# A change to a kernel

A Trainium2 kernel in raw Bass. Each change is traced through the code before it is run; then its result is given, and at the end why.

## The inputs

From the reference program:

~~~python
D_MODEL = 1024
BATCH = 1
SEQ = 512
DEPTH = 2
GRID_W = 64
CTX_LEN = 256
MLA_HEADS = 8
MLA_NOPE = 64
MLA_ROPE = 32
MLA_V = 64
MLA_QK = MLA_NOPE + MLA_ROPE
MLA_WIDTH = MLA_HEADS * MLA_V
Q_RANK = 256
KV_RANK = 128
SC_WIDTH = 256
SC_K = 3
CF_WIDTH = 256
CF_K = 31
D_MIX = MLA_WIDTH + SC_WIDTH + CF_WIDTH
IN_SPLITS = (Q_RANK, KV_RANK, MLA_ROPE, MLA_WIDTH, SC_WIDTH, SC_WIDTH, SC_WIDTH, SC_WIDTH, 2 * CF_WIDTH, CF_WIDTH)
D_IN = Q_RANK + KV_RANK + MLA_ROPE + MLA_WIDTH + 4 * SC_WIDTH + 3 * CF_WIDTH
ROPE_THETA = 10000.0
Q_BLOCK = 128
EPS = 1e-6
LN_EPS = 1e-5
DEPTH_2 = 1
HEAD_DIM = 64
N_HEADS_DIL = 8
N_HEADS_FOX = 8
D_DIL = N_HEADS_DIL * HEAD_DIM
D_FOX = N_HEADS_FOX * HEAD_DIM
D_MIX_2 = D_DIL + D_FOX
D_IN_2 = 3 * D_DIL + 3 * D_FOX + N_HEADS_FOX
DILATED_BRANCHES = ((128, 1), (512, 4), (2048, 16))
SEG = 128
BLOCK_Q = 128
N_BUCKETS = 32
MAX_DISTANCE = 2048
N_GROUPS = 4
EXPERTS_PER_GROUP = 8
N_EXPERTS = N_GROUPS * EXPERTS_PER_GROUP
D_EXPERT = 256
def setup_inputs(seed=0):
    out = dict(first_inputs(seed))
    for name, value in second_inputs(seed + 1).items():
        if name != "x":
            out[name + "_2"] = value
    return out
def setup_inputs(seed=0):
    import zlib
    import numpy as np
    out = dict(_drawn_inputs(seed))
    spreads = {}
    factors = {'q_norm_w': 8.0,
     'kv_norm_w': 5.466,
     'q_head_norm_w': 8.0,
     'k_head_norm_w': 8.0,
     'cf_conv_b': 3.1,
     'cf_ln_w': 4.962,
     'cf_ln_b': 4.354,
     'cf_pw_b': 3.43,
     'out_norm_dil_2': 4.054,
     'out_norm_fox_2': 3.52,
     'ffn_norm_2': 3.076,
     'b_router_group_2': 8.0,
     'b_router_expert_2': 8.0,
     'final_norm_2': 2.739}
    for name, (base, spread) in spreads.items():
        noise = np.random.default_rng([zlib.crc32(name.encode()), seed]).standard_normal(out[name].shape)
        drawn = base * np.exp(spread * noise) if base else spread * noise
        out[name] = __import__('jax').numpy.asarray(drawn.astype(out[name].dtype))
    for name, factor in factors.items():
        out[name] = (out[name] * factor).astype(out[name].dtype)
    return out
~~~

## The kernel

This version passes the check below. Parts that the changes do not touch are left out, as marked.

~~~python
from contextlib import ExitStack
import numpy as np
import concourse.bass as bass
from concourse import mybir
F32 = mybir.dt.float32
U32 = mybir.dt.uint32
I32 = mybir.dt.int32
ACT = mybir.ActivationFunctionType
ALU = mybir.AluOpType
AX = mybir.AxisListType.X
P = 128
D = 1024
# ... lines 13 to 17 left out
LAYER = {0: 0, 1: 0, 2: 1, 3: 1}
FULL = (0, 1, 3)
# ... lines 20 to 26 left out
CF_K, SC_K = 31, 3
# ... lines 28 to 36 left out
ROWS = [("norm_w", 8), ("b_mod", 24), ("q_norm_w", 2), ("kv_norm_w", 1), ("sc_conv_w", 6),
# ... lines 38 to 41 left out
    at, out = 0, {}
# ... lines 43 to 46 left out
ROW, NROW = row_starts(ROWS)
ROWB, NROWB = row_starts(ROWS2)
class Event:
    def __init__(self, sem, counts):
        self.sem, self.counts = sem, counts
    def through(self, i):
        return sum(n for k, n in self.counts.items() if k <= i)
    def at(self, i, j):
        return self.through(i - 1) + j + 1
# ... lines 56 to 73 left out
def attention_turns(tiles, heads, lag):
    jobs = tiles * heads
# ... lines 76 to 83 left out
def build(nc, a, out):
    with ExitStack() as ctx:
# ... lines 86 to 92 left out
        RH = sb("RH", [P, 8, 512])
        RY = sb("RY", [P, 8, 512])
        RK = sb("RK", [P, 6144])
        RM = sb("RM", [P, 10240])
        RING = sb("RING", [P, 3, 4096])
        WS = sb("WS", [P, 3072])
        TMP = sb("TMP", [P, 2, 512])
        GB = sb("GB", [P, D])
# ... lines 101 to 103 left out
        CST = sb("CST", [P, 6 * P + 160])
        COL = sb("COL", [P, 2, NROW])
# ... lines 106 to 110 left out
        SMALL = sb("SMALL", [P, 96])
# ... lines 112 to 117 left out
        PS = ctx.enter_context(nc.psum_tensor("PS", [P, 8, 512], F32))
        IDENT, FLIP, BEFORE, TRI, ONES = (CST[:, n * P:(n + 1) * P] for n in range(5))
        COS, SIN, IOTA = CST[:, 640:704], CST[:, 704:768], CST[:, 768:800]
        MEAN = CST[:, 800:928]
# ... lines 122 to 125 left out
        epsc, lneps = SMALL[:, 68:69], SMALL[:, 69:70]
        HALF = SMALL[:, 72:80]
        DEN = sb("DEN", [P, 2, 16])
        RDEN = sb("RDEN", [P, 16])
        NMX2 = sb("NMX2", [P, 4])
        OSS = sb("OSS", [P, 4])
        HT, YT = RH, RY
        XN = RY[:, :, :].rearrange("p a b -> p (a b)").rearrange("p (t d) -> p t d", t=4)
        RHf = RH[:, :, :].rearrange("p a b -> p (a b)")
        KT = RK[:, :].rearrange("p (h s) -> p h s", h=8)
        GA = RM[:, 0:2048].rearrange("p (t c) -> p t c", t=4)
        U = RM[:, 2048:3712].rearrange("p (t c) -> p t c", t=4)
        V = RM[:, 3712:6784].rearrange("p (t c) -> p t c", t=6)
# ... lines 139 to 144 stand in the diff
        PT = [WS[:, 1536 + 768 * n:1536 + 768 * n + 768].rearrange("p (j q) -> p j q", j=6) for n in range(2)]
        SQR = WS[:, 2048:3072]
        MR = [GB[0:2, 512 * n:512 * n + 512] for n in range(2)]
        DG = WS[:, 0:1024].rearrange("p (k c) -> p k c", k=8)
        TMPf = TMP[:, :, :].rearrange("p a b -> p (a b)")
        QA, KA, VA = (RK[:, 2048 * n:2048 * n + 2048].rearrange("p (m t) -> p m t", m=4) for n in range(3))
        QF, KF, VF = (RM[:, 2048 * n:2048 * n + 2048].rearrange("p (m t) -> p m t", m=4) for n in range(3))
        CB = RM[:, 6144:10240].rearrange("p (h t) -> p h t", h=8)
        BD, TG = RH, RY
        SP2 = [WS[:, 512 * n:512 * n + 512] for n in range(3)]
# ... lines 155 to 180 left out
        nt = TILES
# ... lines 182 to 184 left out
        jobs = {i: 8 * nt[i] for i in FULL}
        LAG = 5
        turns = {i: attention_turns(nt[i], 8, LAG) for i in FULL}
        turn = {(i,) + k: n for i in FULL for n, k in enumerate(turns[i])}
# ... lines 189 to 198 left out
        slot_used = sem("weights_used")
        p_mr, a_mr, p_mod, v_mod = (sem("modulation_rows"), sem("modulation_rows_copied"), sem("modulation_turned"),
# ... lines 201 to 229 left out
        a_e = event("probs_ready", jobs)
        p_t = event("probs_turned", {i: len(turns[i]) for i in FULL})
        a_t = event("turned_copied", {i: len(turns[i]) for i in FULL})
        p_pv = event("values_summed", jobs)
        v_ao = event("attention_gated", {i: nt[i] for i in FULL})
        v_z = event("conv_done", full)
        p_mu = event("conv_mean", full)
        v_zc = event("conv_centred", full)
        a_zs = event("conv_squares", full)
        p_var = event("conv_variance", full)
        a_rs = event("conv_scale", full)
        v_zn = event("conv_normed", full)
        a_z2 = event("conv_activated", full)
        p_pw = event("pointwise_summed", {i: 2 for i in FULL})
        v_y = event("conv_branch_ready", {i: 2 for i in FULL})
        v_dg = event("gate_diagonal", full)
        p_gb = event("gate_rows", {i: 2 for i in FULL})
        a_gb = event("gate_rows_copied", {i: 2 for i in FULL})
# ... lines 248 to 279 left out
        use = {k: n for n, k in enumerate(plan)}
# ... lines 281 to 311 left out
        def _(sp):
# ... lines 313 to 348 left out
            for n in range(3, NW):
# ... lines 350 to 353 left out
                if plan[n] == ("in_low", 2, 0):
                    sp.wait_ge(p_qk.sem, p_qk.through(1))
                    sp.wait_ge(p_pw.sem, p_pw.through(1))
                    load_layer_weights(1)
                if plan[n] == ("in2", 4, 3):
                    sp.wait_ge(d_rr, 16)
                    sp.wait_ge(p_xt.sem, p_xt.through(4))
# ... lines 361 to 372 left out
            def load_gate_up(e, b, done):
                sp.dma_start(GU[b][:, :, 0:DE], wg[:, bass.ds(e * KC, KC), :]).then_inc(done, 16)
                sp.dma_start(GU[b][:, :, DE:2 * DE], wu[:, bass.ds(e * KC, KC), :]).then_inc(done, 16)
            def load_down(e, b, done):
                sp.dma_start(DN[b], wd[:, bass.ds(e * 2, 2), :]).then_inc(done, 16)
# ... lines 378 to 382 left out
            sp.dma_start(GB[:, :], bass.AP(a["final_norm_2"].tensor, 0, [[0, P], [1, D]])).then_inc(d_fw, 16)
            sp.wait_ge(v_xn.sem, v_xn.through(5))
# ... lines 385 to 418 left out
        def _(g):
            chain = [0]
            def link(ins):
                chain[0] += 1
                ins.then_inc(g_ch, 1)
                g.wait_ge(g_ch, chain[0])
# ... lines 425 to 429 left out
            g.memset(lneps, LN_EPS).then_inc(s_misc, 1)
            def root(dst, src, done, eps=True):
# ... lines 432 to 435 left out
                g.tensor_tensor(dst, src, HALF[:, 0:w], ALU.pow).then_inc(done, 1)
# ... lines 437 to 448 left out
            def finish_heads(i, n, m, t):
                if i in (1, 3):
# ... lines 451 to 461 left out
                    g.tensor_tensor(free(q, [QK, HEADS], [1, 16], off=NOPE + 16), half(TMP[:, 0, 0:256], 16), half(TMP[:, 0, 256:512], 0),
                                    ALU.add).then_inc(g_fin.sem, 1)
# ... lines 464 to 497 left out
            def gather(e, b, ix_sem, ix_val, done):
# ... lines 499 to 501 left out
                g.indirect_dma_start(XG[b], None, xn_d, bass.IndirectOffsetOnAxis(ap=IDX[:, b:b + 1], axis=0)).then_inc(done, 16)
# ... lines 503 to 528 left out
        def _(act):
            chain = [0]
            def link(ins):
                chain[0] += 1
                ins.then_inc(a_ch, 1)
                act.wait_ge(a_ch, chain[0])
            A = act.activation
            act.wait_ge(s_misc, 5)
            for n, (dst, rows) in enumerate(((COLB[:, :], NROWB), (COL[:, 0, :], NROW), (COL[:, 1, :], NROW))):
                act.wait_ge(p_col, n + 1)
                A(dst, PS[:, n, 0:rows], ACT.Copy).then_inc(a_col, 1)
                if n == 0:
                    act.wait_ge(a_col, 1)
                    A(SC2[:, :, 0], COLB[:, 0:8], ACT.Silu)
                    A(SC2[:, :, 1], COLB[:, 8:16], ACT.Silu).then_inc(a_sc, 1)
                if n == 1:
                    act.wait_ge(p_rr, 1)
                    A(RR[:, 0:512], PS[0:8, 4, :], ACT.Copy).then_inc(a_rr, 1)
                    A(RR[:, 512:640], PS[0:8, 5, 0:128], ACT.Copy).then_inc(a_rr, 1)
            def mod_rows(layer, n, bank):
# ... lines 549 to 552 left out
                A(MR[n % 2], PS[0:2, bank, :], ACT.Copy).then_inc(a_mr, 1)
            for n in range(6):
                mod_rows(0, n, 6 + n % 2)
            def row_scale(i):
# ... lines 557 to 559 left out
                for t in range(nt[i]):
# ... lines 561 to 564 left out
                    A(SQR, X[:, X_AT[i] + t, :], ACT.Square, scale=D ** -0.5, accum_out=ss[:, t:t + 1]).then_inc(a_ms.sem, 1)
            def hidden(i):
                T = nt[i] * P
                if i in (0, 2):
                    act.wait_ge(v_mod, 6 if i == 0 else 12)
                for k in range(8):
                    act.wait_ge(p_xt.sem, p_xt.at(i, k))
                    src, dst = PS[:, 2 + k % 2, 0:T], HT[:, k, 0:T]
                    if i < 4:
                        s = 0 if i in (1, 3) else 1
                        A(dst, src, ACT.Identity, scale=AMOD[:, LAYER[i], k, s:s + 1], bias=mod_col(i, 0, k)).then_inc(a_ht.sem, 1)
                    else:
                        c = ROWB["attn_norm_2" if i == 4 else "ffn_norm_2"] + k
                        A(dst, src, ACT.Copy, scale=COLB[:, c:c + 1]).then_inc(a_ht.sem, 1)
            def projections(i):
                T = nt[i] * P
                if i > 0:
                    act.wait_ge(g_kr.sem, g_kr.through(i - 1))
                    act.wait_ge(v_un.sem, v_un.through(i - 1))
                if i == 3:
                    act.wait_ge(v_ss.sem, v_ss.through(2))
# ... lines 586 to 591 left out
                for t in range(nt[i]):
                    act.wait_ge(p_u.sem, p_u.at(i, t))
                    A(U[:, t, 0:width], PS[:, t % 2, 0:width], ACT.Copy).then_inc(a_u.sem, 1)
# ... lines 595 to 602 left out
                for t in range(nt[i]):
                    act.wait_ge(p_u.sem, p_u.at(i, j))
                    A(GA[:, t, :], PS[:, j % 2, :], ACT.Silu).then_inc(a_u.sem, 1)
                    j += 1
                tmp = 0
                for c in range(14):
                    act.wait_ge(p_u.sem, p_u.at(i, j))
                    src = PS[:, j % 2, 0:T]
                    if c in (4, 5, 6, 7, 10, 11):
# ... lines 612 to 614 left out
                        A(TMP[:, tmp % 2, 0:T], src, f).then_inc(a_u.sem, 1)
                        tmp += 1
                    elif c < 2:
                        A(SCP[:, c, 1:1 + T], src, ACT.Copy).then_inc(a_u.sem, 1)
                    elif c < 4:
                        A(YT[:, 4 + c - 2, 0:T], src, ACT.Copy).then_inc(a_u.sem, 1)
                    elif c < 10:
                        A(CFP[:, c - 8, 15:15 + T], src, ACT.Copy).then_inc(a_u.sem, 1)
                    else:
                        A(YT[:, 6 + c - 12, 0:T], src, ACT.Silu).then_inc(a_u.sem, 1)
                    j += 1
            def low_rank(i):
                T = nt[i] * P
                chunks = (0, 1, 2) if i in FULL else (2,)
                for n, c in enumerate(chunks):
                    act.wait_ge(p_ct.sem, p_ct.at(i, n))
                    col = ROW["q_norm_w"] + c
                    A(YT[:, c, 0:T], PS[:, 4 + n % 2, 0:T], ACT.Copy, scale=COL[:, LAYER[i], col:col + 1]).then_inc(a_ct.sem, 1)
            def heads(i):
                kinds = [(m, t) for t in range(nt[i]) for m in ((0, 1) if i in FULL else (1,))]
                N = len(kinds)
                for n in range(N + 2):
                    if n < N:
# ... lines 638 to 642 left out
                        if m == 0:
                            A(free(QKB[n % 3], [384, 2], [1, 384]), PS[:, b:b + 2, 0:384], ACT.Copy).then_inc(a_raw.sem, 1)
                        else:
                            ps = free(PS[:, b, :], [P, HEADS], [1, 64])
                            A(free(QKB[n % 3], [QK, HEADS], [1, NOPE]), ps, ACT.Copy)
                            kt = t + (2 if i in (1, 3) else 0)
                            A(free(V[:, kt, :], [64, HEADS], [1, 64]), free(PS[:, b, :], [P, HEADS], [1, 64], off=64), ACT.Copy).then_inc(a_raw.sem, 1)
# ... lines 650 to 653 left out
                        A(SQ, QKB[n % 3], ACT.Square, scale=QK ** -0.5).then_inc(a_sq.sem, 1)
                    if 2 <= n:
                        k = n - 2
                        m, t = kinds[k]
                        act.wait_ge(p_qt.sem, p_qt.at(i, k))
                        src = free(PS[0:QK, 4, :], [P, HEADS], [1, P])
                        if m == 0:
                            A(free(RHf[0:QK, :], [512, HEADS], [1, P], off=t * P), src, ACT.Copy, scale=SM1).then_inc(a_qt.sem, 1)
                        else:
                            off = (t + (2 if i in (1, 3) else 0)) * P
                            A(KT[0:QK, :, off:off + P], src, ACT.Copy).then_inc(a_qt.sem, 1)
            def attention(i):
# ... lines 666 to 671 stand in the diff
                        if n >= 2:
                            act.wait_ge(p_t.sem, p_t.at(i, turn[(i, "T", n - 2)]))
                        if h == 0 and q >= 2:
                            act.wait_ge(v_ao.sem, v_ao.at(i, q - 2))
                        src = free(PS[:, 2 * (n % 2), :], [1, nk])
                        A(PR[n % 2][:, 0:nk], src, ACT.Exp, bias=nmx[:, n % 4:n % 4 + 1], accum_out=DEN[:, q % 2, h:h + 1]).then_inc(a_e.sem, 1)
                    if 2 <= n <= N + 1:
                        k = n - 2
                        act.wait_ge(p_t.sem, p_t.at(i, turn[(i, "T", k)]))
# ... lines 681 to 710 stand in the diff
                projections(i)
                low_rank(i)
# ... lines 713 to 719 stand in the diff
            fx, fe = WS[0:8, 0:512], WS[0:8, 512:1024]
            for g6 in range(6):
                for m in range(4):
                    act.wait_ge(p_w, w + 1)
                    dst = (QA, KA, VA, QF, KF, VF)[g6][:, m, :]
                    A(dst, PS[:, w % 2, :], ACT.Copy, scale=SM2 if g6 in (0, 3) else 1.0).then_inc(a_w, 1)
                    w += 1
                if g6 == 4:
                    act.wait_ge(p_fp, 1)
                    act.wait_ge(d_wf, 32)
                    A(fx, PS[0:8, 2, :], ACT.Identity, bias=RM[0:8, 6208:6209]).then_inc(a_fx, 1)
                if g6 == 5:
                    act.wait_ge(v_fx, 1)
                    link(A(fe, fe, ACT.Exp, scale=-1.0))
                    A(fe, fe, ACT.Ln, bias=1.0).then_inc(a_fx, 1)
            for n in range(16):
                act.wait_ge(p_w, w + 1)
                dst = BD[:, n, :] if n < 8 else CB[:, n - 8, :]
                A(dst, PS[:, w % 2, :], ACT.Copy).then_inc(a_w, 1)
                w += 1
            for n in range(64 + 10):
                if n < 64:
# ... lines 742 to 747 left out
                    A(s, s, ACT.Exp, scale=-1.0, bias=NMX2[:, n % 4:n % 4 + 1], accum_out=DEN[:, q % 2, h:h + 1]).then_inc(a_e2, 1)
                if 2 <= n <= 65:
# ... lines 750 to 754 left out
                    A(PT2[k % 3][:, 0:nj, :], free(PS[:, 4 + k % 2, :], [P, nj], [1, P]), ACT.Copy).then_inc(a_t2, 1)
                q, r = divmod(n - 16 - 4, 16)
                if r == 0 and 0 <= q < 4:
                    act.wait_ge(v_o1, 2 * q + 2)
                    for m in range(2):
                        last = A(GB[:, 512 * m:512 * m + 512], TMP[:, m, :], ACT.Square, scale=512 ** -0.5, accum_out=OSS[:, m:m + 1])
# ... lines 761 to 763 left out
            for t in range(4):
                act.wait_ge(v_lg, t + 1)
                e = RM[:, 9600 + 64 * t:9664 + 64 * t]
                A(e[:, 0:4], RM[:, 8064 + 64 * t:8068 + 64 * t], ACT.Exp, bias=e[:, 8:9], accum_out=e[:, 9:10])
                A(e[:, 10:11], e[:, 11:12], ACT.Exp).then_inc(a_lg, 1)
            def half_tile(e, b):
                act.wait_ge(m_gu, e + 1)
                A(SG[b], PS[:, b, 0:DE], ACT.Silu).then_inc(m_sg, 1)
            def copies(e, b):
                act.wait_ge(m_ht, e + 1)
                A(HET[b], free(PS[:, 6, :], [P, 2], [1, P]), ACT.Copy).then_inc(m_hc, 1)
            def rows(e, b):
                act.wait_ge(m_dn, 2 * e + 1)
                A(YO[b][:, 0:512], PS[:, 2, :], ACT.Copy).then_inc(m_ya, 1)
# ... lines 778 to 803 left out
            with act.If(spilled > 0):
                with act.Fori(0, SPILL) as t:
                    act.wait_ge(o_gu, t + 1)
                    A(SG[0], PS[:, 0, 0:DE], ACT.Silu).then_inc(o_sg, 1)
                    act.wait_ge(o_ht, t + 1)
                    A(HET[0], free(PS[:, 6, :], [P, 2], [1, P]), ACT.Copy).then_inc(o_hc, 1)
                    act.wait_ge(o_dn, t + 1)
                    act.wait_ge(m_st[0], 16 * (NE // 2))
                    A(free(YO[0], [1, 1024]), free(PS[:, 2, :], [1, 1024]), ACT.Copy).then_inc(o_ya, 1)
                    act.wait_ge(o_ya, t + 1)
                    act.dma_start(y_d[bass.ds(t * CAP + NE * CAP, CAP), :], YO[0]).then_inc(o_st, 16)
            for t in range(4):
                act.wait_ge(v_g, 2 * t + 2)
                A(XN[:, t, :], X[:, 2 + t, :], ACT.Square, scale=D ** -0.5, accum_out=ss[:, t:t + 1]).then_inc(a_fm, 1)
# ... lines 818 to 821 left out
        def _(v):
            chain = [0]
            def link(ins):
                chain[0] += 1
                ins.then_inc(v_ch, 1)
                v.wait_ge(v_ch, chain[0])
            def modulation(layer, n, bank):
                done = 6 * layer + n + 1
                v.wait_ge(p_mod, done)
# ... lines 831 to 839 left out
                last.then_inc(v_mod, 1)
                v.wait_ge(v_mod, done)
            def norm_rows(i):
                if i in (1, 2, 4, 5):
                    v.wait_ge(p_o.sem, p_o.through({1: 0, 2: 1, 4: 3, 5: 4}[i]))
                if i == 3:
                    v.wait_ge(p_qk.sem, p_qk.through(2))
                for t in range(nt[i]):
                    v.wait_ge(g_rs.sem, g_rs.at(i, t))
                    v.tensor_scalar(XN[:, t, :], X[:, X_AT[i] + t, :], rs[:, t:t + 1], None, ALU.mult).then_inc(v_xn.sem, 1)
            def projections(i):
                T = nt[i] * P
                q = Q_RANK if i in FULL else 0
                for t in range(nt[i]):
# ... lines 854 to 856 left out
                    v.tensor_scalar(U[:, t, q:q + KV_RANK], U[:, t, q:q + KV_RANK], urs[:, 2 * t + 1:2 * t + 2], None,
                                    ALU.mult).then_inc(v_un.sem, 1)
                if i not in FULL:
                    return
                for tmp, c in enumerate((4, 5, 6, 7, 10, 11)):
# ... lines 862 to 864 left out
                    v.tensor_tensor(dst, dst, TMP[:, tmp % 2, 0:T], ALU.mult).then_inc(v_f.sem, 1)
            def heads(i):
                N = units[i]
                kinds = [(m, t) for t in range(nt[i]) for m in ((0, 1) if i in FULL else (1,))]
                for n in range(N + 1):
                    if n < N:
# ... lines 871 to 875 left out
                        v.tensor_scalar(h, h, EPS, None, ALU.add).then_inc(v_ss.sem, 1)
                    if n >= 1:
# ... lines 878 to 880 left out
                        for h in range(HEADS):
                            row = QKB[k % 3][:, h * QK:(h + 1) * QK]
                            r = hrs[:, 8 * (k % 2) + h:8 * (k % 2) + h + 1]
                            last = v.scalar_tensor_tensor(row, row, r, HW[:, LAYER[i], m, :], ALU.mult, ALU.mult)
                        last.then_inc(v_qs.sem, 1)
            STEPS = SC_K + 1 + CF_K
            def conv_step(i, s):
                T = nt[i] * P
                L = LAYER[i]
                if s == 0:
                    v.wait_ge(v_f.sem, v_f.through(i))
                for b in range(2):
                    v.wait_ge(v_ch, chain[0] - 1)
                    acc = Z[:, b, 0:T]
                    if s < SC_K:
                        w = COL[:, L, ROW["sc_conv_w"] + 2 * s + b:ROW["sc_conv_w"] + 2 * s + b + 1]
                        src = SCP[:, b, s:s + T]
                    elif s > SC_K:
                        k = s - SC_K - 1
                        w = COL[:, L, ROW["cf_conv_w"] + 2 * k + b:ROW["cf_conv_w"] + 2 * k + b + 1]
                        src = CFP[:, b, k:k + T]
                    if s == 0:
                        ins = v.tensor_scalar(acc, src, w, None, ALU.mult)
                    elif s == SC_K:
                        ins = v.tensor_tensor(YT[:, 4 + b, 0:T], YT[:, 4 + b, 0:T], acc, ALU.mult)
                    elif s == SC_K + 1:
                        bias = COL[:, L, ROW["cf_conv_b"] + b:ROW["cf_conv_b"] + b + 1]
                        ins = v.tensor_scalar(acc, src, w, bias, ALU.mult, ALU.add)
                    else:
                        ins = v.scalar_tensor_tensor(acc, src, w, acc, ALU.mult, ALU.add)
                    if s == STEPS - 1 and b == 1:
# ... lines 912 to 915 left out
            def attention(i):
                N = jobs[i]
                nk = 256 if i == 0 else 768
                done = 0
                for n in range(N + LAG + 1):
                    if n < N:
# ... lines 922 to 924 left out
                    if r == 0 and 0 <= q < nt[i]:
                        v.wait_ge(p_pv.sem, p_pv.at(i, 8 * q + 7))
                        if q >= 2:
                            v.wait_ge(p_t.sem, p_t.at(i, turn[(i, "A", q - 2)]))
                        v.wait_ge(a_e.sem, a_e.at(i, 8 * q + 7))
                        link(v.reciprocal(RDEN[:, 0:8], DEN[:, q % 2, 0:8]))
                        ao = free(TMP[:, q % 2, :], [64, 8], [1, 64])
                        link(v.tensor_tensor(ao, free(PS[:, 6 + q % 2, :], [64, 8], [1, 64]), free(RDEN[:, :], [1, 8], [0, 64]), ALU.mult))
                        v.tensor_tensor(TMP[:, q % 2, :], TMP[:, q % 2, :], GA[:, q, :], ALU.mult).then_inc(v_ao.sem, 1)
# ... lines 934 to 962 stand in the diff
                    v.wait_ge(a_gb.sem, a_gb.through(i))
                for c in range(2):
                    for t in range(nt[i]):
                        v.wait_ge(p_o.sem, p_o.at(i, j))
                        xt = X[:, X_AT[i] + t, 512 * c:512 * c + 512]
                        if i < 4:
                            link(v.tensor_tensor(TMP[:, j % 2, :], PS[:, j % 2, :], GB[:, 512 * c:512 * c + 512], ALU.mult))
                            v.tensor_tensor(xt, xt, TMP[:, j % 2, :], ALU.add).then_inc(v_o.sem, 1)
                        else:
                            v.tensor_tensor(xt, xt, PS[:, j % 2, :], ALU.add).then_inc(v_o.sem, 1)
                        j += 1
            for n in range(6):
                modulation(0, n, 6 + n % 2)
            for i in (0, 1, 2, 3):
                norm_rows(i)
                projections(i)
# ... lines 979 to 985 stand in the diff
            v.wait_ge(a_fx, 1)
            v.scalar_tensor_tensor(fe, fx, -1.0, fx, ALU.mult, ALU.max).then_inc(v_fx, 1)
            v.wait_ge(a_fx, 2)
            link(v.scalar_tensor_tensor(fx, fx, 0.0, fe, ALU.min, ALU.subtract))
            link(v.memset(fe, 1.0))
            link(v.tensor_tensor_scan(fs, fe, fx, 0.0, ALU.mult, ALU.add))
            v.tensor_scalar(NCT[:, :], fs, -1.0, None, ALU.mult).then_inc(v_fx, 1)
            for n in range(64 + 10):
                q, r = divmod(n - 16 - 9, 16)
                if r == 0 and 0 <= q < 4:
                    v.wait_ge(p_a2, q + 1)
                    for m in range(2):
                        c = ROWB["out_norm_dil_2"] + 4 * m
                        last = v.tensor_tensor(YT[:, 4 * m:4 * m + 4, q * P:(q + 1) * P], free(PS[:, 4 + m, :], [P, 4], [1, P]),
                                               free(COLB[:, c:c + 4], [1, 4], [0, P]), ALU.mult)
                    last.then_inc(v_at2, 1)
                if n < 64:
# ... lines 1003 to 1012 left out
                    v.tensor_tensor_reduce(SP2[n % 3][:, 0:nk], PS[:, n % 4, 0:nk], b, -1.0, 3.0e38, ALU.add, ALU.min,
                                           NMX2[:, n % 4:n % 4 + 1]).then_inc(v_mx2, 1)
                o, r = divmod(n - 8 - 3, 8)
                if r == 0 and 0 <= o < 8:
# ... lines 1017 to 1023 left out
                    v.tensor_tensor(free(TMP[:, m, :], [64, 8], [1, 64]), free(PS[:, 6 + m, :], [64, 8], [1, 64]),
                                    free(rden, [1, 8], [0, 64]), ALU.mult).then_inc(v_o1, 1)
                q, r = divmod(n - 16 - 6, 16)
                if r == 0 and 0 <= q < 4:
                    v.wait_ge(g_or, q + 1)
                    v.wait_ge(v_o1, 2 * q + 2)
                    for m in range(2):
                        last = v.tensor_scalar(TMP[:, m, :], TMP[:, m, :], OSS[:, 2 + m:3 + m], None, ALU.mult)
# ... lines 1032 to 1049 left out
            for t in range(4):
# ... lines 1051 to 1068 left out
                v.tensor_tensor(S[t][:, 11:12], M8b[t][:, 1:2], M8b[t][:, 0:1], ALU.subtract).then_inc(v_lg, 1)
# ... lines 1070 to 1112 left out
            def turned(b, done):
# ... lines 1114 to 1116 left out
                last.then_inc(done, 1)
# ... lines 1118 to 1120 left out
            def product(e, b):
                v.wait_ge(m_sg, e + 1)
                v.tensor_tensor(HE[b], SG[b], PS[:, b, DE:2 * DE], ALU.mult).then_inc(m_he, 1)
# ... lines 1124 to 1156 left out
            with v.If(spilled > 0):
                with v.Fori(0, SPILL) as t:
# ... lines 1159 to 1161 left out
                    v.tensor_tensor(HE[0], SG[0], PS[:, 0, DE:2 * DE], ALU.mult).then_inc(o_he, 1)
            j = 0
            for t in range(4):
                for k in range(2):
# ... lines 1166 to 1169 left out
                    v.scalar_tensor_tensor(X[:, 2 + t, :], src, WGT[:, t, k:k + 1], X[:, 2 + t, :], ALU.mult, ALU.add).then_inc(v_g, 1)
                    j += 1
            v.wait_ge(d_fw, 16)
            for t in range(4):
                v.wait_ge(g_fn, t + 1)
                link(v.tensor_scalar(X[:, 2 + t, :], X[:, 2 + t, :], rs[:, t:t + 1], None, ALU.mult))
                v.tensor_tensor(X[:, 2 + t, :], X[:, 2 + t, :], GB[:, :], ALU.mult).then_inc(v_fn, 1)
        @block.tensor
        def _(pe):
            mm, tr = pe.matmul, pe.transpose
# ... lines 1180 to 1183 left out
            def release(bank=5):
                mm(PS[:, bank, 510:512], IDENT, SC2[:, 0, :], start=True, stop=True).then_inc(slot_used, 1)
# ... lines 1186 to 1203 left out
            mm(PS[0:8, 5, 0:128], RB, OH[:, 512:640], start=True, stop=True).then_inc(p_rr, 1)
# ... lines 1205 to 1209 left out
            for n in range(7):
                if n < 6:
                    if n >= 2:
                        pe.wait_ge(v_mod, n - 1)
# ... lines 1214 to 1217 left out
            pe.wait_ge(v_mod, 6)
# ... lines 1219 to 1227 left out
            def projections(i):
                pe.wait_ge(a_ht.sem, a_ht.through(i))
                T = nt[i] * P
# ... lines 1231 to 1274 left out
            def heads(i):
                kinds = [(m, t) for t in range(nt[i]) for m in ((0, 1) if i in FULL else (1,))]
                N = len(kinds)
                pe.wait_ge(a_ct.sem, a_ct.through(i))
                pe.wait_ge(a_u.sem, a_u.through(i))
                pe.wait_ge(s_lw, 48 * (LAYER[i] + 1))
# ... lines 1281 to 1303 left out
            def attention(i):
                N = jobs[i]
                nk = 256 if i == 0 else 768
                nj = nk // P
                pe.wait_ge(a_qt.sem, a_qt.through(i))
                pe.wait_ge(a_raw.sem, a_raw.through(i))
                mods = 0
                for n in range(N + LAG + 1):
                    if n < N:
                        q, h = divmod(n, 8)
                        if n >= 2:
                            pe.wait_ge(a_e.sem, a_e.at(i, n - 2))
                        for c0 in range(0, nk, 512):
                            w = min(512, nk - c0)
                            last = mm(PS[:, 2 * (n % 2) + c0 // 512, 0:w], RHf[0:QK, h * 512 + q * P:h * 512 + (q + 1) * P],
                                      KT[0:QK, h, c0:c0 + w], start=True, stop=True)
                        last.then_inc(p_s.sem, 1)
                    if 2 <= n <= N + 1:
                        k = n - 2
                        at = turn[(i, "T", k)]
                        pe.wait_ge(a_e.sem, a_e.at(i, k))
                        if at >= 1:
                            pe.wait_ge(a_t.sem, a_t.at(i, at - 1))
# ... lines 1327 to 1329 left out
                    if 3 <= n <= N + 2:
                        k = n - 3
                        q, h = divmod(k, 8)
                        pe.wait_ge(a_t.sem, a_t.at(i, turn[(i, "T", k)]))
                        if h == 0 and q >= 2:
                            pe.wait_ge(v_ao.sem, v_ao.at(i, q - 2))
                            if i < 2:
                                pe.wait_ge(v_mod, 6 + (q - 1 if i == 0 else q + 1))
                        for j in range(nj):
                            last = mm(PS[:, 6 + q % 2, 64 * h:64 * h + 64], PT[k % 2][:, j, :], V[:, j, 64 * h:64 * h + 64],
# ... lines 1340 to 1342 left out
                    if r == 0 and 0 <= q < nt[i]:
                        at = turn[(i, "A", q)]
                        pe.wait_ge(v_ao.sem, v_ao.at(i, q))
                        pe.wait_ge(a_t.sem, a_t.at(i, at - 1))
                        for c in range(4):
                            last = tr(PS[:, 4, c * P:(c + 1) * P], TMP[:, q % 2, c * P:(c + 1) * P], IDENT)
                        last.then_inc(p_t.sem, 1)
                        if i in (0, 1):
                            n1 = q + (0 if i == 0 else 2)
                            mod_rows(1, n1, 6 + q % 2)
# ... lines 1353 to 1389 stand in the diff
                j = 0
                for c in range(2):
                    w = loaded(("out" if i < 4 else "out2", i, c))
# ... lines 1393 to 1403 stand in the diff
                projections(i)
                low_rank(i)
# ... lines 1406 to 1412 stand in the diff
                    pe.wait_ge(a_raw.sem, a_raw.through(i))
            turn_rows(4)
            pe.wait_ge(a_ht.sem, a_ht.through(4))
            w = 0
            for g6 in range(6):
                wt = loaded(("in2", 4, g6))
                for m in range(4):
                    if w >= 2:
                        pe.wait_ge(a_w, w - 1)
                    for k in range(8):
                        tile = slice(m * P, (m + 1) * P)
                        if g6 in (2, 5):
                            last = mm(PS[:, w % 2, :], HT[:, k, tile], wt[:, k, :], start=(k == 0), stop=(k == 7))
                        else:
                            last = mm(PS[:, w % 2, :], wt[:, k, tile], HT[:, k, :], start=(k == 0), stop=(k == 7))
                    last.then_inc(p_w, 1)
                    w += 1
                release()
                if g6 == 3:
                    pe.wait_ge(d_wf, 32)
                    for k in range(8):
                        last = mm(PS[0:8, 2, :], WF[:, k, :], HT[:, k, :], start=(k == 0), stop=(k == 7))
                    last.then_inc(p_fp, 1)
            pe.wait_ge(d_tg, 16)
            for h in range(8):
                pe.wait_ge(a_w, w - 1)
                mm(PS[:, w % 2, :], FLIP, TG[:, h, :], start=True, stop=True).then_inc(p_w, 1)
# ... lines 1440 to 1442 left out
            for h in range(8):
                pe.wait_ge(a_w, w - 1)
                mm(PS[:, w % 2, :], SEL8[:, h * P:(h + 1) * P], NCT[:, :], start=True, stop=True).then_inc(p_w, 1)
                w += 1
            pe.wait_ge(a_w, w)
            for n in range(64 + 10):
                if n < 64:
# ... lines 1450 to 1456 left out
                    last = mm(PS[:, n % 4, 0:nk], qq[lo:lo + 64, hh // 2, q * P:(q + 1) * P], kk[lo:lo + 64, hh // 2, 0:nk],
                              start=True, stop=(h < 8))
                    if h >= 8:
                        last = mm(PS[:, n % 4, nk - P:nk], IDENT, TRI, start=False, stop=True)
# ... lines 1461 to 1493 left out
            pe.wait_ge(a_ht.sem, a_ht.through(5))
# ... lines 1495 to 1508 left out
            def turn_tile(b, done):
                for k in range(8):
                    last = tr(PS[:, 4 + k // 4, (k % 4) * P:(k % 4 + 1) * P], XG[b][:, k * P:(k + 1) * P], IDENT)
                last.then_inc(done, 1)
            def gate_up(b, done):
                for k in range(8):
                    last = mm(PS[:, b, :], XGT[b][:, k, :], GU[b][:, k, :], start=(k == 0), stop=(k == 7))
                last.then_inc(done, 1)
            def turn_hidden(b, done):
                for j in range(2):
                    last = tr(PS[:, 6, j * P:(j + 1) * P], HE[b][:, j * P:(j + 1) * P], IDENT)
                last.then_inc(done, 1)
            def down(b, c, done):
                for j in range(2):
                    last = mm(PS[:, 2 + c, :], HET[b][:, j, :], DN[b][:, j, 512 * c:512 * c + 512], start=(j == 0), stop=(j == 1))
                if done is not None:
                    last.then_inc(done, 1)
# ... lines 1526 to 1590 left out
    before = np.triu(np.ones((P, P), np.float32), 1)
# ... lines 1592 to 1631 left out
~~~

## The check

Each version is built for the chip and then run in the instruction-level simulator with its race detector on. The run must end, and the outputs must be finite and agree with the reference within bounds. A version can fail by a data race, a semaphore race, a deadlock, NaN or inf, wrong values, a read of memory that it has not written, or a refusal by the build. The simulator fills memory that was never written with NaN and refuses most reads of bytes that still belong to an earlier tile.

## Change 1, to the kernel above

~~~diff
--- before.py
+++ after.py
@@ -139,6 +139,8 @@
         SCP = RM[:, 6784:7812].rearrange("p (b t) -> p b t", b=2)
         CFP = RM[:, 7812:8896].rearrange("p (b t) -> p b t", b=2)
         Z = RM[:, 8896:9920].rearrange("p (b t) -> p b t", b=2)
+        ZS = RM[:, 2048:3072].rearrange("p (b t) -> p b t", b=2)
+        ZR = RM[:, 3072:3584]
         QKB = [WS[:, 768 * n:768 * n + 768] for n in range(3)]
         SQ = WS[:, 2304:3072]
         PR = [WS[:, 768 * n:768 * n + 768] for n in range(2)]
@@ -666,6 +668,10 @@
                 N = jobs[i]
                 nk = 256 if i == 0 else 768
                 for n in range(N + LAG + 1):
+                    if n == N - 2:
+                        conv_squares(i)
+                    if n == N - 1:
+                        conv_scale(i)
                     if n < N:
                         q, h = divmod(n, 8)
                         act.wait_ge(v_mx.sem, v_mx.at(i, n))
@@ -681,30 +687,36 @@
                         if k >= 2:
                             act.wait_ge(p_pv.sem, p_pv.at(i, k - 2))
                         A(PT[k % 2][:, 0:nk // P, :], free(PS[:, 4, :], [P, nk // P], [1, P]), ACT.Copy).then_inc(a_t.sem, 1)
+                    if n == N + 1:
+                        conv_silu(i)
                     q, r = divmod(n - 7 - LAG, 8)
                     if r == 0 and 0 <= q < nt[i]:
                         act.wait_ge(p_t.sem, p_t.at(i, turn[(i, "A", q)]))
                         A(YT[:, 0:4, q * P:(q + 1) * P], free(PS[:, 4, :], [P, 4], [1, P]), ACT.Copy).then_inc(a_t.sem, 1)
                         if i < 2:
                             mod_rows(1, q + (0 if i == 0 else 2), 6 + q % 2)
-            def conv_norm(i):
+            def conv_squares(i):
                 T = nt[i] * P
-                L = LAYER[i]
                 act.wait_ge(v_zc.sem, v_zc.at(i, 0))
                 for b in range(2):
-                    last = A(TMP[:, b, 0:T], Z[:, b, 0:T], ACT.Square)
+                    last = A(ZS[:, b, 0:T], Z[:, b, 0:T], ACT.Square)
                 last.then_inc(a_zs.sem, 1)
+            def conv_scale(i):
+                T = nt[i] * P
                 act.wait_ge(p_var.sem, p_var.at(i, 0))
-                link(A(GB[:, 0:T], PS[:, 1, 0:T], ACT.Ln, bias=lneps))
-                A(GB[:, 0:T], GB[:, 0:T], ACT.Exp, scale=-0.5).then_inc(a_rs.sem, 1)
+                link(A(ZR[:, 0:T], PS[:, 6, 0:T], ACT.Ln, bias=lneps))
+                A(ZR[:, 0:T], ZR[:, 0:T], ACT.Exp, scale=-0.5).then_inc(a_rs.sem, 1)
+            def conv_silu(i):
+                T = nt[i] * P
                 act.wait_ge(v_zn.sem, v_zn.at(i, 0))
                 for b in range(2):
                     w, o = ROW["cf_ln_w"] + b, ROW["cf_ln_b"] + b
-                    last = A(Z[:, b, 0:T], Z[:, b, 0:T], ACT.Silu, scale=COL[:, L, w:w + 1], bias=COL[:, L, o:o + 1])
+                    last = A(Z[:, b, 0:T], Z[:, b, 0:T], ACT.Silu, scale=COL[:, LAYER[i], w:w + 1], bias=COL[:, LAYER[i], o:o + 1])
                 last.then_inc(a_z2.sem, 1)
+            def gate_copies(i):
                 for c in range(2):
                     act.wait_ge(p_gb.sem, p_gb.at(i, c))
-                    A(GB[:, 512 * c:512 * c + 512], PS[:, 4 + c, :], ACT.Copy).then_inc(a_gb.sem, 1)
+                    A(GB[:, 512 * c:512 * c + 512], PS[:, 5 + c, :], ACT.Copy).then_inc(a_gb.sem, 1)
             for i in (0, 1, 2, 3):
                 row_scale(i)
                 hidden(i)
@@ -713,7 +725,7 @@
                 heads(i)
                 if i in FULL:
                     attention(i)
-                    conv_norm(i)
+                    gate_copies(i)
             row_scale(4)
             hidden(4)
             w = 0
@@ -934,29 +946,37 @@
                     q, r = divmod(n - 7 - LAG, 8)
                     if r == 0 and 0 <= q < nt[i] and i < 2:
                         modulation(1, q + (0 if i == 0 else 2), 6 + q % 2)
-                    while done < STEPS and done * N < (n + 1) * STEPS:
+                    if n == N - 3:
+                        conv_centre(i)
+                    if n == N:
+                        conv_norm(i)
+                    while done < STEPS and done * (N - 4) < (n + 1) * STEPS:
                         conv_step(i, done)
                         done += 1
+            def conv_centre(i):
+                T = nt[i] * P
+                v.wait_ge(p_mu.sem, p_mu.at(i, 0))
+                for b in range(2):
+                    last = v.tensor_tensor(Z[:, b, 0:T], Z[:, b, 0:T], PS[:, 6, 0:T], ALU.subtract)
+                last.then_inc(v_zc.sem, 1)
             def conv_norm(i):
                 T = nt[i] * P
-                L = LAYER[i]
-                v.wait_ge(p_mu.sem, p_mu.at(i, 0))
-                for b in range(2):
-                    last = v.tensor_tensor(Z[:, b, 0:T], Z[:, b, 0:T], PS[:, 0, 0:T], ALU.subtract)
-                last.then_inc(v_zc.sem, 1)
                 v.wait_ge(a_rs.sem, a_rs.at(i, 0))
                 v.wait_ge(v_zc.sem, v_zc.at(i, 0))
                 for b in range(2):
-                    last = v.tensor_tensor(Z[:, b, 0:T], Z[:, b, 0:T], GB[:, 0:T], ALU.mult)
+                    last = v.tensor_tensor(Z[:, b, 0:T], Z[:, b, 0:T], ZR[:, 0:T], ALU.mult)
                 last.then_inc(v_zn.sem, 1)
+            def conv_branch(i):
+                T = nt[i] * P
+                for m in range(2):
+                    v.wait_ge(p_pw.sem, p_pw.at(i, m))
+                    pb = COL[:, LAYER[i], ROW["cf_pw_b"] + m:ROW["cf_pw_b"] + m + 1]
+                    v.scalar_tensor_tensor(YT[:, 6 + m, 0:T], PS[:, 2 + m, 0:T], pb, YT[:, 6 + m, 0:T], ALU.add, ALU.mult).then_inc(v_y.sem, 1)
+            def gate_diagonals(i):
                 v.wait_ge(p_pv.sem, p_pv.through(i))
                 for k in range(8):
                     last = v.tensor_scalar(DG[:, k, :], IDENT, mod_col(i, 2, k), None, ALU.mult)
                 last.then_inc(v_dg.sem, 1)
-                for m in range(2):
-                    v.wait_ge(p_pw.sem, p_pw.at(i, m))
-                    pb = COL[:, L, ROW["cf_pw_b"] + m:ROW["cf_pw_b"] + m + 1]
-                    v.scalar_tensor_tensor(YT[:, 6 + m, 0:T], PS[:, 2 + m, 0:T], pb, YT[:, 6 + m, 0:T], ALU.add, ALU.mult).then_inc(v_y.sem, 1)
             def residual(i):
                 j = 0
                 if i < 4:
@@ -979,7 +999,8 @@
                 heads(i)
                 if i in FULL:
                     attention(i)
-                    conv_norm(i)
+                    conv_branch(i)
+                    gate_diagonals(i)
                     residual(i)
             norm_rows(4)
             fx, fe, fs = WS[0:8, 0:512], WS[0:8, 512:1024], WS[0:8, 1024:1536]
@@ -1353,37 +1374,46 @@
                             pe.wait_ge(a_mr, 6 + n1 + 1)
                             release(6 + q % 2)
                             mod_columns(1, n1, 6 + q % 2)
-            def conv_norm(i):
+                    if n == N - 3:
+                        conv_mean(i)
+                    if n == N - 2:
+                        conv_variance(i)
+                    if n == N + 3:
+                        pointwise(i)
+            def conv_mean(i):
                 T = nt[i] * P
                 pe.wait_ge(v_z.sem, v_z.at(i, 0))
-                pe.wait_ge(a_e.sem, a_e.through(i))
+                pe.wait_ge(v_ao.sem, v_ao.at(i, nt[i] - 2))
+                if i < 2:
+                    pe.wait_ge(v_mod, 6 + (1 if i == 0 else 5))
                 for b in range(2):
-                    last = mm(PS[:, 0, 0:T], MEAN, Z[:, b, 0:T], start=(b == 0), stop=(b == 1))
+                    last = mm(PS[:, 6, 0:T], MEAN, Z[:, b, 0:T], start=(b == 0), stop=(b == 1))
                 last.then_inc(p_mu.sem, 1)
+            def conv_variance(i):
+                T = nt[i] * P
                 pe.wait_ge(a_zs.sem, a_zs.at(i, 0))
                 for b in range(2):
-                    last = mm(PS[:, 1, 0:T], MEAN, TMP[:, b, 0:T], start=(b == 0), stop=(b == 1))
+                    last = mm(PS[:, 6, 0:T], MEAN, ZS[:, b, 0:T], start=(b == 0), stop=(b == 1))
                 last.then_inc(p_var.sem, 1)
+            def pointwise(i):
+                T = nt[i] * P
                 pe.wait_ge(a_z2.sem, a_z2.at(i, 0))
+                pe.wait_ge(a_e.sem, a_e.through(i))
                 for m in range(2):
                     for b in range(2):
                         last = mm(PS[:, 2 + m, 0:T], WPW[:, b, m * P:(m + 1) * P], Z[:, b, 0:T], start=(b == 0), stop=(b == 1))
                     last.then_inc(p_pw.sem, 1)
+            def gate_rows(i):
                 pe.wait_ge(v_dg.sem, v_dg.at(i, 0))
-                if i < 2:
-                    pe.wait_ge(v_mod, 8 if i == 0 else 12)
-                pe.wait_ge(a_t.sem, a_t.through(i))
+                pe.wait_ge(a_rs.sem, a_rs.at(i, 0))
                 for c in range(2):
                     for k in range(4):
-                        last = mm(PS[:, 4 + c, k * P:(k + 1) * P], ONES, DG[:, 4 * c + k, :], start=True, stop=True)
+                        last = mm(PS[:, 5 + c, k * P:(k + 1) * P], ONES, DG[:, 4 * c + k, :], start=True, stop=True)
                     last.then_inc(p_gb.sem, 1)
             def output(i):
-                pe.wait_ge(v_zc.sem, v_zc.through(i))
-                pe.wait_ge(a_rs.sem, a_rs.through(i))
                 if i < 4:
                     pe.wait_ge(v_y.sem, v_y.through(i))
-                    pe.wait_ge(a_t.sem, a_t.through(i))
-                    pe.wait_ge(a_gb.sem, a_gb.through(i))
+                    pe.wait_ge(a_t.sem, a_t.at(i, turn[(i, "T", jobs[i] - 1)]))
                 else:
                     pe.wait_ge(v_at2, 4)
                     pe.wait_ge(v_mx2, 64)
@@ -1393,11 +1423,15 @@
                     for t in range(nt[i]):
                         if j >= 2:
                             pe.wait_ge(v_o.sem, v_o.at(i, j - 2))
+                        if i < 4 and j == nt[i] - 1:
+                            pe.wait_ge(a_t.sem, a_t.through(i))
                         for k in range(8):
                             last = mm(PS[:, j % 2, :], YT[:, k, t * P:(t + 1) * P], w[:, k, :], start=(k == 0), stop=(k == 7))
                         last.then_inc(p_o.sem, 1)
+                        if i < 4 and j == 0:
+                            gate_rows(i)
                         j += 1
-                    release()
+                    release(4)
                 pe.wait_ge(v_o.sem, v_o.through(i))
             for i in (0, 1, 2, 3):
                 turn_rows(i)
@@ -1406,7 +1440,6 @@
                 heads(i)
                 if i in FULL:
                     attention(i)
-                    conv_norm(i)
                     output(i)
                 else:
                     pe.wait_ge(a_qt.sem, a_qt.through(i))
~~~

### Trace

1. The diff, hunk by hunk.
   - Names: `ZS` = RM 2048:3072 and `ZR` = RM 3072:3584 are added.
   - ACT: `conv_norm` is split into `conv_squares` (n=N-2), `conv_scale` (n=N-1), `conv_silu` (n=N+1) and `gate_copies` after the loop. Squares go to ZS instead of TMP, the scale to ZR instead of GB. Variance is read from bank 6, gate rows from banks 5 and 6.
   - DVE: `conv_centre` runs at n=N-3 and `conv_norm` at n=N. Conv steps are packed into N-4 turns. `conv_branch` and `gate_diagonals` follow.
   - PE: `conv_mean` runs at N-3, `conv_variance` at N-2, `pointwise` at N+3. `gate_rows` comes after the first output product. `output` loses the waits on `v_zc`, `a_rs` and `a_gb`, splits its wait on `a_t`, and uses `release(4)`.

2. Sizes. The TILES line is left out. With context 256 and sequence 512, and `nk = 256 if i == 0`, nt is 2 for i=0 and 4 for i=1 and i=3. N is 16 or 32, and nt-1 is odd.

3. Do ZS and ZR cover live bytes? U is RM 2048:3712, V starts at 3712 and GA ends at 2048, so only U is hit. ACT reaches `conv_squares` after it has waited for every `p_ct` and every `p_qt` of this i. U's normalising writes and PE reads lie behind `p_ct`; key rotation feeds the rows turned under `p_qt`. ZS is written for b=0,1 over 0:T, exactly what PE reads, and ZR over 0:T, exactly what DVE reads. Both are plain F32 SBUF operands. For the next i, ACT refills U after having waited for `p_var` (ZS read) and `v_zn` (ZR read). The overlay is ordered both ways.

4. Are the conv steps finished before the mean? STEPS = 3+1+31 = 35. For N=16 the test is `done * 12 < (n + 1) * 35`: n=0 gives steps 0,1,2; n=5 reaches 18 steps; n=11 gives done < 35, so all 35. For N=32 the divisor is 28 and step 34 falls by n=27. That is N-5 in both cases, and `conv_centre` comes at N-3. `v_z` is issued in time.

5. Is bank 6 free at PE n=N-3? Tile nt-2 is even and sums in bank 6. Its last head is job N-9, multiplied at n=N-6. Its A turn satisfies n-12 = 8(nt-2), so n=N-4. DVE's read of the bank is covered by `v_ao.at(i, nt[i] - 2)`. For i<2 the same n=N-4 turn runs `mod_rows(1, n1, 6)`. At i=0, n1=0 makes `v_mod` 7, matched by 6+1; at i=1, n1=4 makes 11, matched by 6+5. The last tile sums in bank 7 and its modulation uses bank 7 as well. Nothing is pending in bank 6.

6. Later owners of bank 6. Mean is read by DVE before `v_zc`; ACT waits for it and then issues `a_zs`, for which PE waits before writing variance. ACT reads variance before `a_rs`, and `gate_rows` waits for `a_rs`. The chain has no gap, and the Trainium skill's "PSUM — Partial Sum Buffer" rule of guarding by bank is met here.

7. Could the three queues lock? PE at N-3 needs `v_z` and the DVE modulation of N-4, both earlier than DVE's wait for `p_mu`. ACT at the head of N-2 needs `v_zc`, from DVE N-3, which needs only scores N-3 and PE's mean. PE N-2 first needs `a_e` of N-4 and `a_t` of T(N-5), both from ACT before N-2; then variance needs `a_zs`. ACT's `conv_scale` needs `p_var` from PE N-2. DVE's `conv_norm` at N needs `a_rs`, issued before exp N-1. ACT's `conv_silu` at N+1 follows T(N-1)'s copy and needs `v_zn`.

8. The turn in which DVE takes the last tile is in a left-out line. If it came as early as n=N, ahead of `conv_norm`, it would need `p_pv` of N-1; that PE product needs T(N-1)'s copy, which ACT issues before `conv_silu`. Either placement proceeds. PE's `pointwise` at N+3 needs `a_z2`, and the last A turn comes at N+4. No cycle forms.

9. Is Z touched in place too early? The mean read ends before centring (`p_mu`); squares are read before normalising (`v_zc` to `a_zs` to `p_var` to `a_rs`); SiLU follows `v_zn`; pointwise follows `a_z2`. The next i's conv steps come after DVE's wait for `p_pw`. DVE also waits `v_zc` before its own second in-place pass, so the unsafe same-engine read the Trainium skill's "VectorE: DVE Perf Modes" describes does not arise. ACT's Ln and Exp on ZR are separated by `link`.

10. Pointwise banks 2 and 3: the last scores there are job N-1, and `a_e.through(i)` covers the exp and, through `v_mx`, the DVE maximum. Output banks 0 and 1 are covered by the same wait, so dropping `v_zc` and `a_rs` costs nothing: mean and variance no longer use those banks.

11. Could an output product read a YT tile not yet copied? Entry waits for T(N-1), made at n=N+1; A(nt-2) was made at N-4 and so is included. At i=0, j=0 reads tile 0, and j=1 first waits for `a_t.through(0)`. At i=1, j=0..2 read tiles 0..2, and j=3 waits. For c=1 everything is ready. YT rows 4..7 are covered by `v_y.through(i)`, which follows the DVE gating of rows 4 and 5.

12. Gate rows in bank 5: T turns with nk=768 spread 6*128 columns over banks 4 and 5; the entry wait on T(N-1) retires the last ACT read. A(nt-1) uses bank 4 only. `release(4)` comes after j=nt-1 has waited for the A copy, and it avoids bank 5, which ACT may be reading. At i=4 the `v_at2` wait protects bank 4. The next user of banks 5 and 6 comes after PE's `v_o.through(i)`, which DVE reaches only past `a_gb.through(i)`.

13. The dropped `v_mod` 8/12 wait guarded a bank shared with modulation. Bank 7 is not written by `gate_rows`, and its next writer follows `v_o`, later in DVE order than the modulation. GB also holds MR; ACT writes the gate only after `p_gb`, behind PE's `mod_columns`. TMP is rewritten by `residual` after `p_o`, which is behind the A turn that read it. DG overlays PR, with `p_pv.through(i)` kept ahead of it. `load_layer_weights(1)` still waits for the last WPW reader, `p_pw`.

14. Forecast: no race, cycle or stale read follows from the printed lines. The riskiest new access is the mean product into bank 6 inside the attention loop; the waits on `v_ao.at(i, nt[i] - 2)` and on `v_mod` 7 or 11 close it. The arithmetic is unchanged, so values should stay in bounds. Remaining doubt lies in left-out lines such as the gpsimd use of U. A pass is expected.

Verdict before the run: it passes the check (chance of passing: 88 in 100).

### Result

The version passed the check.

## Why change 1 passed

A near version failed with a data race:

~~~text
PsumBankConflict: PSUM bank conflict (core 0): PE WRITE(PS) and the earlier Activation READ(PS) both use PSUM bank 5, partitions 0-31, and nothing orders them: the earlier instruction is Activation instruction #105 and engine PE is only synchronized with Activation instructions through #104.
Prior Instruction I-1113 : ACT Activation wait:S[gate_rows]>=1 out=[dt.float32@GB_set:[[1024, 128], [1, 512]]] in=[dt.float32@PS_set+2560:[[4096, 128], [1, 512]], 0, 1, 0] func=ActivationFunctionType.Copy  update:S[gate_rows_copied]++1
[cut]
~~~

From that version to this one:

~~~diff
--- before.py
+++ after.py
@@ -1432,5 +1432,5 @@
                             gate_rows(i)
                         j += 1
-                    release()
+                    release(4)
                 pe.wait_ge(v_o.sem, v_o.through(i))
             for i in (0, 1, 2, 3):
~~~

The easiest place to break was the slot release inside `output(i)`. `gate_rows(i)` now runs after the `j == 0` product and fills `PS[:, 5 + c, :]`. ACT's `gate_copies` reads banks 5 and 6 while PE continues with output products. PE's last ACT wait before the release is `a_t.through(i)` at `j == nt[i] - 1`, and that covers only the last turned copy, which ACT issues before the gate copies. The old kernel had `pe.wait_ge(a_gb.sem, a_gb.through(i))` at the head of `output`, which made `release()` with its default `bank=5` safe. The change removes that wait.

`release(4)` keeps it right: bank 4's last ACT reader is the copy that `a_t.through(i)` covers. The near version differs only in `release()`. Its message names ACT #105, a Copy waiting on `gate_rows` >= 1 and reading `PS_set+2560`. Since 2560 = 5 * 512, this is the c=0 gate copy from bank 5. PE was synchronized only through #104. That is likely the modulation-row copy that ACT issues after the last turned copy, for which PE waits with `pe.wait_ge(a_mr, 6 + n1 + 1)`. The PE write is not identified by instruction, but the one-line difference makes it the release product.

The rule, from the message and the Trainium skill's PSUM page, is that order is owed per bank and quadrant. The release writes only columns 510:512, yet it shares the bank with the read.

The trace in hindsight. The forecast was right. Step 12 decided it: it saw that `release(4)` follows the `a_t.through(i)` wait and "avoids bank 5, which ACT may be reading", exactly the near version's fault. Step 14 instead ranked the mean product in bank 6 as riskiest; its closing by `v_ao` and `v_mod` 7 or 11 recounts correctly. The conv schedule of steps 4 and 5 also recounts: all 35 steps by n=11 and n=27, A turn at N-4. One sentence of step 13 is false by the printed code: the dropped `v_mod` 8/12 wait did not guard a bank that the old gate rows shared with modulation, since they wrote `PS[:, 4 + c, :]`, banks 4 and 5, while modulation uses `6 + q % 2`, banks 6 and 7. The slip does not alter the forecast, because the new gate rows share only bank 6 with modulation, and `conv_mean` waits for `v_mod` 7 or 11 before that bank is reused. Step 2 inferred the tile counts because the TILES line is left out. Steps 3 and 8 leaned partly on left-out lines: the Pool use of U, and DVE's last-tile turn. The pass settles both for the checker; neither was run on a chip.

To carry over. When a change moves PSUM results to other banks and drops a consumer wait from the matmul queue, check every small helper product with a default bank, such as a slot release, against reads that the dropped wait used to order.
